# A change to a kernel

A Trainium2 kernel in Tile for eight cores. Each change is traced through the code before it is run; then its result is given, and at the end why.

## The inputs

From the reference program:

~~~python
D_MODEL = 1024
BATCH = 1
SEQ = 256
DEPTH = 2
N_MIXERS = 2
N_SSM_LAYERS = (DEPTH + 1) // 2
N_ATTN_LAYERS = DEPTH // 2
SSM_WIDTH = D_MODEL
SSM_GROUP = 16
SSM_GROUPS = SSM_WIDTH // SSM_GROUP
SSM_STATE = 64
DT_MIN = 1e-3
DT_MAX = 1e-1
HEAD_DIM = 128
N_HEADS = D_MODEL // HEAD_DIM
ATTN_WIDTH = N_HEADS * HEAD_DIM
ROT_DIM = HEAD_DIM // 4
ROPE_THETA = 500000.0
MOBA_BLOCK = 256
MOBA_TOPK = 3
Q_CHUNK = 128
NORM_EPS = 1e-6
kernel_name = "hybrid_s5_moba_interleaved"
~~~

The reference program's inputs, by name, type and shape, before any split over the cores:

~~~text
x: bfloat16 [1, 256, 1024]
norm_g: bfloat16 [2, 1024]
ssm_w_in: bfloat16 [1, 1024, 2048]
ssm_a_re: bfloat16 [1, 64, 64]
ssm_a_im: bfloat16 [1, 64, 64]
ssm_log_dt: bfloat16 [1, 64]
ssm_b_re: bfloat16 [1, 64, 64, 16]
ssm_b_im: bfloat16 [1, 64, 64, 16]
ssm_c_re: bfloat16 [1, 64, 16, 64]
ssm_c_im: bfloat16 [1, 64, 16, 64]
ssm_d: bfloat16 [1, 1024]
ssm_w_glu: bfloat16 [1, 1024, 1024]
ssm_b_glu: bfloat16 [1, 1024]
ssm_w_out: bfloat16 [1, 1024, 1024]
attn_w_in: bfloat16 [1, 1024, 4096]
attn_q_gain: bfloat16 [1, 128]
attn_k_gain: bfloat16 [1, 128]
attn_w_out: bfloat16 [1, 1024, 1024]
~~~

## The kernel

This version passes the check below.

~~~python
import math
from concourse import mybir
import concourse.bass as bass
A = mybir.AluOpType
AF = mybir.ActivationFunctionType
F32 = mybir.dt.float32
BF = mybir.dt.bfloat16
HF = mybir.dt.float16
I32 = mybir.dt.int32
X = mybir.AxisListType.X
EPS = 1e-6
MAGIC = 12582912.0
TWO_PI = 6.2831845
T = 4
NCH = 256 // T
HC = NCH // 2
NP = T + 1
def input_shard_spec():
    S = ("core_a", "core_b", "hbm")
    return {
        "x": (None, None, S),
        "norm_g": (None, S),
        "ssm_a_re": (None, S, None),
        "ssm_a_im": (None, S, None),
        "ssm_log_dt": (None, S),
        "ssm_b_re": (None, S, None, None),
        "ssm_b_im": (None, S, None, None),
        "ssm_c_re": (None, S, None, None),
        "ssm_c_im": (None, S, None, None),
        "ssm_d": (None, S),
        "ssm_w_glu": (None, None, S),
        "ssm_b_glu": (None, S),
        "ssm_w_out": (None, None, S),
        "attn_w_out": (None, None, S),
    }
def bc(ap, axis, shape):
    return ap.unsqueeze(axis).broadcast_to(shape)
def kernel(tc, ins, outs):
    nc = tc.nc
    V, S, G, PE, SY = nc.vector, nc.scalar, nc.gpsimd, nc.tensor, nc.sync
    out = outs[0]
    D = mybir.DependencyInfo(mybir.DependencyClass.Sync, mybir.DependencyReason.DATA)
    with tc.sbuf_pool(name="sb", bufs=1) as sb, tc.psum_pool(name="ps", bufs=1) as pp:
        def st(name, shape, dt=F32):
            return sb.tile(shape, dt, name=name)
        def pt(name, shape, tag, dt=F32):
            return pp.tile(shape, dt, name=name, tag="b%d" % tag)
        def ex(name, dt=HF):
            return [st(name + str(b), [128, 8, 128], dt) for b in range(2)]
        x_all, y_all, y2_all, h_all, o_all, f_all = ex("x_all"), ex("y_all"), ex("y2_all"), ex("h_all"), ex("o_all"), ex("f_all", BF)
        ssx_all = st("ssx_all", [128, 8, 2])
        ssh_all = [st("ssh_all%d" % b, [128, 8, 1]) for b in range(2)]
        shared = [t[:] for t in x_all + y_all + y2_all + h_all + o_all + f_all + ssh_all] + [ssx_all[:]]
        with tc.manual_schedule(), tc.collective(replica_groups=[list(range(8))], sems=15, shared_outs=shared) as cc:
            seq = [0]
            def gather(dst, src, repeat="R p f -> S p R f", sizes=None):
                n = seq[0]
                seq[0] += 1
                cc.remote_dma_broadcast_einops(dst, src, remote_sem=cc.sems[n], repeat=repeat, sizes=sizes)
                trig = cc.last_trigger
                cc.wait_inc(cc.sems[n], 16, acquire=[dst])
                return trig
            def gather_rows(dst, src):
                return gather(dst, src, "R (q k) f -> S (R q) k f", {"k": 8})
            def after(ins_, trg):
                tc.add_manual_dep(ins_.ins, trg.ins.name, D, reason="after send")
            def groups4(name):
                return ins[name][0].rearrange("(i g) p -> (g p) i", g=2)
            ldt, mk = st("ldt", [1, 8], BF), st("mk", [1, 2, 128], BF)
            x_nat = st("x_nat", [128, 2, 128], BF)
            ng = st("ng", [128, 2], BF)
            lib, lrb = st("lib", [128, 4], BF), st("lrb", [128, 4], BF)
            Bn = [st("Bn%d" % r, [128, 4, 16], BF) for r in range(2)]
            def load_b(eng, r):
                eng.dma_start(out=Bn[r][:], in_=ins["ssm_b_im" if r else "ssm_b_re"][0].rearrange("(i g) p c -> (g p) i c", g=2))
            S.preload_act_table_set("exp_and_others")
            SY.dma_start(out=ldt[:], in_=ins["ssm_log_dt"][:, :])
            SY.dma_start(out=lrb[:], in_=groups4("ssm_a_re"))
            SY.dma_start(out=lib[:], in_=groups4("ssm_a_im"))
            SY.dma_start(out=x_nat[:], in_=ins["x"][0].rearrange("(b p) n -> p b n", p=128))
            SY.dma_start(out=ng[:], in_=ins["norm_g"].rearrange("l p -> p l"))
            load_b(SY, 1)
            load_b(SY, 0)
            pid = SY.partition_id()
            spid = S.partition_id()
            w_u, w_z = ([st("w_%s%d" % (n, j), [128, 4, 128], BF) for j in range(2)] for n in "uz")
            wsrc = ins["ssm_w_in"][0].rearrange("(p k) (h n) -> p h k n", p=128, h=2)
            def load_win(t, h, j):
                e, n = (SY, pid) if h else (S, spid)
                return e.dma_start(out=t[j][:], in_=wsrc[:, h, 4 * j:4 * j + 4, bass.ds(n * 128, 128)])
            Cn = [st("Cn%d" % r, [128, 64], BF) for r in range(2)]
            wrm = st("wrm", [128, 512], BF)
            V.memset(wrm[:], 0.0)
            ident, idh = st("ident", [128, 128], BF), st("idh", [128, 128], HF)
            V.memset(ident[:], 1.0)
            rfi, pos, pcol = st("rfi", [128, 16]), st("pos", [128, 2]), st("pcol", [128, 2], I32)
            cst, rf = st("cst", [128, 16]), st("rf", [128, 16])
            V.memset(cst[:, 9:10], -math.log(2 * math.pi))
            V.memset(mk[:], 0.0)
            for g in range(2):
                V.memset(mk[:, g, 64 * g:64 * g + 64], 1.0)
            kmp, kmr = st("kmp", [128, NP]), st("kmr", [128, NCH])
            G.affine_select(out=ident[:], in_=ident[:], compare_op=A.is_equal, fill=0.0, base=0,
                            pattern=[[-1, 128]], channel_multiplier=1)
            G.iota(rfi[:], pattern=[[1, 16]], base=0, channel_multiplier=0, allow_small_or_imprecise_dtypes=True)
            G.iota(pos[:], pattern=[[128, 2]], base=0, channel_multiplier=1, allow_small_or_imprecise_dtypes=True)
            G.iota(kmp[:], pattern=[[1, NP]], base=0, channel_multiplier=0, allow_small_or_imprecise_dtypes=True)
            G.iota(kmr[:], pattern=[[T, NCH]], base=0, channel_multiplier=0, allow_small_or_imprecise_dtypes=True)
            G.iota(pcol[:, 0:1], pattern=[[0, 1]], base=0, channel_multiplier=1)
            for r, n in ((0, "ssm_c_re"), (1, "ssm_c_im")):
                G.dma_start(out=Cn[r][:], in_=ins[n][0].rearrange("g c p -> (g c) p"))
            S.activation(rf[:], rfi[:], AF.Exp, scale=-math.log(500000.0) / 16.0, bias=cst[:, 9:10])
            load_win(w_u, 0, 0)
            ra, rt = st("ra", [128, 2, 2, 16]), st("rt", [128, 2, 16])
            for b in range(2):
                S.activation(ra[:, 1, b], rf[:], AF.Copy, scale=pos[:, b:b + 1])
            V.memset(cst[:, 4:8], -0.5)
            V.memset(cst[:, 8:9], math.pi / 2)
            V.memset(cst[:, 10:11], EPS / 2)
            W = [st("W%d" % r, [128, T, 4, 2, 16], BF) for r in range(2)]
            tb = [st("tb%d" % b, [128, 2, 128], HF) for b in range(2)]
            cmask = st("cmask", [128, 128], BF)
            Vt = st("Vt", [128, T, 2, 4, 2, 16], BF)
            Kl = st("Kl", [128, T, 32], BF)
            MT = st("MT", [128, 2, 4, NCH])
            Q = [st("Q%d" % j, [128, 2, 4, NCH + 2], BF) for j in range(2)]
            mag = st("mag", [128, NP, 4])
            V.memset(Vt[:], 0.0)
            V.tensor_copy(idh[:], ident[:])
            for r in range(2):
                V.memset(W[r][:], 0.0)
            def warm(t, n):
                for _ in range(n):
                    PE.matmul(t[:], wrm[:, 0:128], wrm[:], start=True, stop=True)
            def bank(name, tag, n):
                t = pt(name, [128, 512], tag)
                warm(t, n)
                return t[:, 0:128]
            for j in range(2):
                V.memset(Q[j][:, :, :, 0:2], 0.0)
            pmask = st("pmask", [128, 2])
            V.tensor_scalar(pcol[:, 1:2], pcol[:, 0:1], 4, 1, op0=A.logical_shift_right, op1=A.bitwise_and)
            V.tensor_copy(pmask[:, 1:2], pcol[:, 1:2])
            V.tensor_scalar(pmask[:, 0:1], pmask[:, 1:2], -1.0, 1.0, op0=A.mult, op1=A.add)
            dt_, dtp, phi, t0, t1, den, rden, ivr, ivi = (st("sm%d" % j, [128, 4])[:] for j in range(9))
            u_ps = [pt("u_ps%d" % b, [128, 512], 4 + b) for b in range(2)]
            warm(u_ps[0], 2)
            xt_ps = pt("xt_ps", [128, 2, 128], 0, BF)
            dt_ps = pt("dt_ps", [128, 4], 1)
            xg = [st("xg%d" % b, [128, 128], HF) for b in range(2)]
            ssx = st("ssx", [128, 2])
            scr, scr2 = st("scr", [128, 128], BF), st("scr2", [128, 128], BF)
            for g in range(2):
                PE.matmul(dt_ps[:], mk[:, g], ldt[:].rearrange("o (i g) -> o g i", g=2)[:, g], start=(g == 0), stop=(g == 1))
            S.activation(dt_, dt_ps[:], AF.Exp)
            S.activation(dtp, dt_ps[:], AF.Exp, bias=cst[:, 9:10])
            load_win(w_u, 0, 1)
            db, bg = st("db", [128, 1], BF), st("bg", [128, 1], BF)
            SY.dma_start(out=db[:], in_=ins["ssm_d"].rearrange("l p -> p l"))
            SY.dma_start(out=bg[:], in_=ins["ssm_b_glu"].rearrange("l p -> p l"))
            warm(u_ps[0], 3)
            for b in range(2):
                PE.transpose(xt_ps[:, b], x_nat[:, b], ident[:])
            rs0, rs0b = st("rs0", [128, 4]), st("rs0b", [128, 2])
            angp, angpt = st("angp", [128, 2, NP, 4]), st("angpt", [128, NP, 4])
            angr, angrt = st("angr", [128, 2, 4, NCH]), st("angrt", [128, 4, NCH])
            abp, klr = st("abp", [128, 2, NP, 4]), st("klr", [128, NP, 4])
            rotb = st("rotb", [128, 3, 4, NCH], BF)
            rcs = st("rcs", [128, 2, 2, 16])
            shp = [128, NP, 4]
            V.tensor_tensor(klr[:], bc(lrb[:], 1, shp), bc(kmp[:], 2, shp), op=A.mult)
            V.tensor_tensor(den, lrb[:], lrb[:], op=A.mult)
            V.tensor_tensor(klr[:], klr[:], bc(dt_, 1, shp), op=A.mult)
            S.activation(mag[:], klr[:], AF.Exp)
            S.preload_act_table_set("trig_and_small")
            V.tensor_tensor(phi, lib[:], dtp, op=A.mult)
            V.tensor_tensor(t1, lib[:], lib[:], op=A.mult)
            V.tensor_tensor(angp[:, 1], bc(phi, 1, shp), bc(kmp[:], 2, shp), op=A.mult)
            V.tensor_scalar(t0, phi, MAGIC, MAGIC, op0=A.add, op1=A.subtract)
            V.tensor_tensor(den, den, t1, op=A.add)
            V.tensor_scalar(angpt[:], angp[:, 1], MAGIC, MAGIC, op0=A.add, op1=A.subtract)
            V.tensor_tensor(phi, phi, t0, op=A.subtract)
            G.tensor_tensor(angr[:, 1], bc(phi, 2, [128, 4, NCH]), bc(kmr[:], 1, [128, 4, NCH]), op=A.mult)
            for b, sc in enumerate((scr, scr2)):
                V.scalar_tensor_tensor(sc[:], x_nat[:, b], 1.0 / 1024, x_nat[:, b], op0=A.mult, op1=A.mult, accum_out=ssx[:, b:b + 1])
            ngf = st("ngf", [128, 1])
            G.tensor_copy(ngf[:], ng[:, 1:2])
            trig = gather(ssx_all[:], ssx[:])
            V.tensor_tensor(angp[:, 1], angp[:, 1], angpt[:], op=A.subtract)
            V.reciprocal(rden, den)
            V.tensor_scalar(rt[:], ra[:, 1], MAGIC, MAGIC, op0=A.add, op1=A.subtract)
            V.scalar_tensor_tensor(angp[:, 0], angp[:, 1], -1.0, angp[:, 1], op0=A.mult, op1=A.max)
            for b in range(2):
                V.tensor_scalar(xg[b][:], xt_ps[:, b], ng[:, 0:1], None, op0=A.mult)
            V.tensor_tensor(ivr, lrb[:], rden, op=A.mult)
            V.tensor_tensor(ivi, lib[:], rden, op=A.mult)
            V.tensor_tensor(ra[:, 1], ra[:, 1], rt[:], op=A.subtract)
            mgr, mgi = st("mgr", [128, NP, 4]), st("mgi", [128, NP, 4])
            V.tensor_tensor(mgr[:], mag[:], bc(ivr, 1, [128, NP, 4]), op=A.mult)
            V.tensor_tensor(mgi[:], mag[:], bc(ivi, 1, [128, NP, 4]), op=A.mult)
            gather_rows(x_all[0][:], xg[0][:])
            gather_rows(x_all[1][:], xg[1][:])
            for j in range(2):
                after(load_win(w_z, 1, j), trig)
            w_glu, w_out, w_ao = (st(n, [128, 8, 128], BF) for n in ("w_glu", "w_out", "w_ao"))
            w_at = [st("w_at%d" % q, [128, 8, 2, 128], BF) for q in range(2)]
            asrc = ins["attn_w_in"][0].rearrange("(p k) (q n) -> p q k n", p=128, q=4)
            def load_wat(q, k0=0, k1=8):
                return SY.dma_start(out=w_at[q // 2][:, k0:k1, q % 2], in_=asrc[:, q, k0:k1, bass.ds(pid * 128, 128)])
            SY.dma_start(out=w_glu[:], in_=ins["ssm_w_glu"][0].rearrange("(p k) n -> p k n", p=128))
            gb = st("gb", [128, 2, 128], BF)
            SY.dma_start(out=gb[:, 0], in_=ins["attn_q_gain"][:, :].broadcast_to([128, 128]))
            SY.dma_start(out=gb[:, 1], in_=ins["attn_k_gain"][:, :].broadcast_to([128, 128]))
            SY.dma_start(out=w_out[:], in_=ins["ssm_w_out"][0].rearrange("(p k) n -> p k n", p=128))
            load_wat(0)
            load_wat(1)
            load_wat(2)
            def sincos(dst, ang):
                S.activation(ang[:, 0], ang[:, 1], AF.Abs)
                S.activation(dst[:, 1], ang[:, 1], AF.Sin, scale=TWO_PI)
                S.activation(dst[:, 0], ang[:, 0], AF.Sin, scale=-TWO_PI, bias=cst[:, 8:9])
            S.activation(abp[:, 1], angp[:, 1], AF.Sin, scale=TWO_PI)
            S.activation(abp[:, 0], angp[:, 0], AF.Sin, scale=-TWO_PI, bias=cst[:, 8:9])
            f1, f2, sF = (st(n, [128, 2, NP, 4]) for n in ("f1", "f2", "sF"))
            Fk = [st("Fk%d" % r, [128, T, 4], BF) for r in range(2)]
            shF = [128, 2, NP, 4]
            V.tensor_tensor(f1[:], abp[:], bc(mgr[:], 1, shF), op=A.mult)
            V.tensor_tensor(f2[:], abp[:], bc(mgi[:], 1, shF), op=A.mult)
            V.tensor_reduce(rs0[:, 0:2], ssx_all[:].rearrange("p r b -> p b r"), axis=X, op=A.add)
            V.tensor_tensor(sF[:, 0], f1[:, 0], f2[:, 1], op=A.add)
            V.tensor_tensor(sF[:, 1], f1[:, 1], f2[:, 0], op=A.subtract)
            V.tensor_scalar(rs0b[:], rs0[:, 0:2], EPS, None, op0=A.add)
            G.tensor_tensor(rs0[:, 2:4], rs0b[:], cst[:, 4:6], op=A.pow)
            for r in range(2):
                V.tensor_tensor(Fk[r][:], sF[:, r, 1:], sF[:, r, 0:T], op=A.subtract)
            shW = [128, T, 4, 16]
            wt = [st("wt%d" % j, shW, BF) for j in range(4)]
            Bb = [bc(Bn[r][:], 1, shW) for r in range(2)]
            Fb = [bc(Fk[r][:], 3, shW) for r in range(2)]
            def wcomb(r, op):
                for g in range(2):
                    P0 = slice(64 * g, 64 * g + 64)
                    V.tensor_tensor(W[r][P0, :, :, g], wt[2 * r][P0], wt[2 * r + 1][P0], op=op)
            G.tensor_tensor(wt[2][:], Bb[1], Fb[0], op=A.mult)
            V.tensor_tensor(wt[0][:], Bb[0], Fb[0], op=A.mult)
            V.tensor_tensor(wt[1][:], Bb[1], Fb[1], op=A.mult)
            V.tensor_scalar(angrt[:], angr[:, 1], MAGIC, MAGIC, op0=A.add, op1=A.subtract)
            wcomb(0, A.subtract)
            V.tensor_tensor(wt[3][:], Bb[0], Fb[1], op=A.mult)
            wcomb(1, A.add)
            G.tensor_tensor(angr[:, 1], angr[:, 1], angrt[:], op=A.subtract)
            u_n = [st("u_n%d" % b, [128, 128], HF) for b in range(2)]
            uT = st("uT", [128, NCH, T], HF)
            W_ps = [pt("W_ps%d" % r, [128, T, 128], 2 + r, BF) for r in range(2)]
            Wt = [st("Wt%d" % r, [128, T, 128], BF) for r in range(2)]
            uT_ps = [pt("uT_ps%d" % b, [128, 128], 1 if b else 7, HF) for b in range(2)]
            def proj(b):
                for k in range(8):
                    PE.matmul(u_ps[b][:, 0:128], x_all[b][:, k], w_u[k // 4][:, k % 4], start=(k == 0), stop=(k == 7))
            def unorm(b):
                S.activation(u_n[b][:], u_ps[b][:, 0:128], AF.Copy, scale=rs0[:, 2 + b:3 + b])
            def utrans(b):
                PE.transpose(uT_ps[b][:], u_n[b][:], idh[:])
            def ucopy(b):
                S.copy(uT[:, HC * b:HC * b + HC].rearrange("p j t -> p (j t)"), uT_ps[b][:])
            def wtrans(r):
                for k in range(T):
                    PE.transpose(W_ps[r][:, k], W[r][:, k].rearrange("p i g c -> p (i g c)"), ident[:])
            Cm = [st("Cm%d" % r, [128, 2, 64], BF) for r in range(2)]
            C_ps = pt("C_ps", [128, 2, 4, 2, 16], 6, BF)
            Cc = [st("Cc%d" % r, [128, 4, 16], BF) for r in range(3)]
            def cmask2(r):
                for g in range(2):
                    S.activation(Cm[r][:, g], Cn[r][:], AF.Copy, scale=pmask[:, g:g + 1])
            cmask2(0)
            cmask2(1)
            xg2 = st("xg2", [128, 2, 128])
            S.activation(xg2[:], xt_ps[:], AF.Copy, scale=ngf[:])
            warm(u_ps[0], 8)
            proj(0)
            unorm(0)
            for r in range(2):
                PE.transpose(C_ps[:, r].rearrange("p i g c -> p (i g c)"), Cm[r][:].rearrange("p g q -> p (g q)"), ident[:])
            for r in range(2):
                for g in range(2):
                    P0 = slice(64 * g, 64 * g + 64)
                    S.copy(Cc[r][P0], C_ps[P0, r, :, g])
            for g in range(2):
                P0 = slice(64 * g, 64 * g + 64)
                S.activation(Cc[2][P0], C_ps[P0, 0, :, g], AF.Copy, scale=-1.0)
            proj(1)
            unorm(1)
            utrans(0)
            wtrans(0)
            utrans(1)
            wtrans(1)
            ucopy(0)
            sincos(rcs, ra)
            ucopy(1)
            sincos(rotb, angr)
            V.tensor_tensor(abp[:], abp[:], bc(mag[:], 1, [128, 2, NP, 4]), op=A.mult)
            V.tensor_copy(Wt[0][:], W_ps[0][:])
            V.tensor_copy(Wt[1][:], W_ps[1][:])
            shV = [128, T, 4, 16]
            vt = [st("vt%d" % j, shV, BF) for j in range(4)]
            Ab = [bc(abp[:, r, 1:], 3, shV) for r in range(2)]
            Cb = [bc(Cc[r][:], 1, shV) for r in range(3)]
            dbf, dd, hb, zh = st("dbf", [128, 1]), st("dd", [128, 128], BF), st("hb", [128, 1]), st("zh", [128, 2])
            G.tensor_copy(dbf[:], db[:])
            G.tensor_scalar(zh[:], rs0[:, 2:4], 0.5, None, op0=A.mult)
            G.tensor_scalar(hb[:], bg[:], 0.5, None, op0=A.mult)
            for r in (1, 0):
                E = G if r else V
                E.tensor_tensor(vt[2 * r][:], Cb[r], Ab[0], op=A.mult)
                E.tensor_tensor(vt[2 * r + 1][:], Cb[1 + r], Ab[1], op=A.mult)
                for g in range(2):
                    P0 = slice(64 * g, 64 * g + 64)
                    G.tensor_tensor(Vt[P0, :, r, :, g], vt[3 if r else 0][P0], vt[2 if r else 1][P0], op=A.subtract)
            Xp = [pt("Xp%d" % i, [128, 2, NCH], (0, 4, 5, 2)[i]) for i in range(4)]
            for r in range(2):
                for t in range(T):
                    for i in range(4):
                        R = slice(32 * i, 32 * i + 32)
                        PE.matmul(Xp[i][:, r], Wt[r][R, T - 1 - t], uT[R, :, t], start=(t == 0), stop=(t == T - 1),
                                  tile_position=(32 * i, 0))
            Pt = [st("Pt%d" % r, [128, 4, NCH], BF) for r in range(2)]
            rr = st("rr", [128, 2, 2, 4, NCH], BF)
            Xs = st("Xs", [128, 2, 2, NCH], BF)
            for i in range(2):
                S.copy(Xs[:, :, i], Xp[i][:])
            for n, src, o in ((1, Xp[3][:], 3), (1, Xp[2][:], 2), (2, Xs[:].rearrange("p r i j -> p r (i j)"), 0)):
                shp = [128, 2, 2, n * NCH]
                V.tensor_tensor(rr[:, :, :, o:o + n].rearrange("p c r i j -> p c r (i j)"), bc(src, 1, shp),
                                bc(rotb[:, 0:2, o:o + n].rearrange("p c i j -> p c (i j)"), 2, shp), op=A.mult)
            S.copy(MT[:], mag[:, T].unsqueeze(1).unsqueeze(3).broadcast_to([128, 2, 4, NCH]))
            C0 = st("C0", [128, 2, 4, 2, 16], BF)
            S.copy(C0[:, 0], C_ps[:, 0])
            S.activation(C0[:, 1], C_ps[:, 1], AF.Copy, scale=-1.0)
            S.activation(rotb[:, 2], angr[:, 1], AF.Sin, scale=-TWO_PI)
            V.memset(MT[:, :, :, 0:1], 0.0)
            V.tensor_tensor(Pt[0][:], rr[:, 0, 0], rr[:, 1, 1], op=A.add)
            V.tensor_tensor(Pt[1][:], rr[:, 0, 1], rr[:, 1, 0], op=A.subtract)
            Rs = [st("Rs%d" % r, [128, 4, NCH], BF) for r in range(2)]
            for r in range(2):
                V.tensor_tensor_scan(Rs[r][:].rearrange("p i j -> p (i j)"), MT[:, r].rearrange("p i j -> p (i j)"),
                                     Pt[r][:].rearrange("p i j -> p (i j)"), initial=0.0, op0=A.mult, op1=A.add)
            for r in range(2):
                V.tensor_tensor(Q[0][:, r, :, 2:], Rs[r][:], rotb[:, 0], op=A.mult)
                V.tensor_tensor(Q[1][:, r, :, 2:], Rs[r][:], rotb[:, 1 + r], op=A.mult)
            z_ps = [pt("z_ps%d" % b, [128, 128], 7 if b else 1) for b in range(2)]
            zt, sz = ([st(n + str(b), [128, 128], d) for b in range(2)] for n, d in (("zt", F32), ("sz", HF)))
            for b in range(2):
                for k in range(8):
                    PE.matmul(z_ps[b][:], x_all[b][:, k], w_z[k // 4][:, k % 4], start=(k == 0), stop=(k == 7))
            K_ps = pt("K_ps", [128, T, 32], 6)
            for i in range(4):
                R = slice(32 * i, 32 * i + 32)
                for k in range(T):
                    for r in range(2):
                        PE.matmul(K_ps[R, k], W[r][:, k, i].rearrange("p g c -> p (g c)"), C0[:, r, i].rearrange("p g c -> p (g c)"),
                                  start=(r == 0), stop=(r == 1), tile_position=(0, 32 * i))
            S.activation(dd[:], ident[:], AF.Copy, scale=dbf[:])
            S.copy(Kl[:], K_ps[:])
            S.preload_act_table_set("gelu_apprx_tanh_and_others")
            for b in range(2):
                G.memset(tb[b][:], 0.0)
            G.memset(cmask[:], 0.0)
            G.affine_select(out=cmask[:], in_=cmask[:], compare_op=A.is_ge, fill=-1e30, base=0,
                            pattern=[[-1, 128]], channel_multiplier=1)
            y_ps = [bank("y_ps%d" % b, 3 + b, (1 - b) * 3).rearrange("p (j t) -> p j t", t=T) for b in range(2)]
            for b in range(2):
                S.activation(zt[b][:], z_ps[b][:], AF.Tanh, scale=zh[:, b:b + 1])
            yT = [st("yT%d" % b, [128, 128], HF) for b in range(2)]
            for b in range(2):
                J = slice(HC * b, HC * b + HC)
                PE.matmul(y_ps[b][:], dd[:], uT[:, J], start=True, stop=False)
                for k in range(T):
                    for i in range(4):
                        R = slice(32 * i, 32 * i + 32)
                        PE.matmul(y_ps[b][R, :, k:T], Kl[R, k], uT[R, J, 0:T - k], start=False, stop=False,
                                  tile_position=(32 * i, 32 * i))
            for n, (r, q) in enumerate(((0, Q[0][:, 0]), (1, Q[1][:, 0]), (1, Q[0][:, 1]), (0, Q[1][:, 1]))):
                for b in range(2):
                    for t in range(T):
                        for i in range(4):
                            R = slice(32 * i, 32 * i + 32)
                            PE.matmul(y_ps[b][R, :, t], Vt[:, t, r, i].rearrange("p g c -> p (g c)"),
                                      q[:, i, 1 + HC * b:1 + HC * b + HC],
                                      start=False, stop=(n == 3 and t == T - 1), tile_position=(0, 32 * i))
            for b in range(2):
                act = S.activation(yT[b][:], y_ps[b][:].rearrange("p j t -> p (j t)"), AF.Gelu_apprx_tanh)
                gather_rows(y_all[b][:], yT[b][:])
            after(load_wat(3, 0, 4), act)
            ctab, stab = st("ctab", [128, 2, 2, 128]), st("stab", [128, 2, 2, 2, 16])
            for b in range(2):
                for h in range(2):
                    shp = [128, 2, 16]
                    G.tensor_tensor(ctab[:, b, :, 16 * h:16 * h + 16], gb[:, :, 16 * h:16 * h + 16], bc(rcs[:, 0, b], 1, shp), op=A.mult)
                    G.tensor_tensor(stab[:, b, :, h], gb[:, :, 16 - 16 * h:32 - 16 * h], bc(rcs[:, 1, b], 1, shp), op=A.mult)
            G.tensor_scalar(stab[:, :, :, 0], stab[:, :, :, 0], -1.0, None, op0=A.mult)
            for b in range(2):
                G.tensor_copy(ctab[:, b, :, 32:], gb[:, :, 32:])
            sT_ps = pt("sT_ps", [128, 2, 128], 2, HF)
            szT = st("szT", [128, 2, 128], HF)
            wz = [st("wz%d" % b, [128, 128]) for b in range(2)]
            for b in range(2):
                V.tensor_scalar(zt[b][:], zt[b][:], 1.0, rs0[:, 2 + b:3 + b], op0=A.add, op1=A.mult)
                V.tensor_tensor(sz[b][:], z_ps[b][:], zt[b][:], op=A.mult)
                PE.transpose(sT_ps[:, b], sz[b][:], idh[:])
            S.activation(szT[:], sT_ps[:], AF.Copy, scale=0.25)
            for b in range(2):
                V.tensor_tensor(wz[b][:], yT[b][:], szT[:, b], op=A.mult)
            g_ps = [bank("g_ps%d" % b, 5 * b, (1 - b) * 3) for b in range(2)]
            th, y2 = ([st(n + str(b), [128, 128], d) for b in range(2)] for n, d in (("th", F32), ("y2", HF)))
            for b in range(2):
                for k in range(8):
                    PE.matmul(g_ps[b][:], w_glu[:, k], y_all[b][:, k], start=(k == 0), stop=(k == 7))
                act = S.activation(th[b][:], g_ps[b][:], AF.Tanh, scale=0.5, bias=hb[:])
                V.scalar_tensor_tensor(y2[b][:], th[b][:], 1.0, wz[b][:], op0=A.add, op1=A.mult)
                gather_rows(y2_all[b][:], y2[b][:])
            after(load_wat(3, 4, 8), act)
            S.preload_act_table_set("exp_and_others")
            h_ps = [bank("h_ps%d" % b, 6 - 4 * b, (1 - b) * 5) for b in range(2)]
            hn_ps = [pt("hn_ps%d" % b, [128, 128], 3 + b) for b in range(2)]
            hg = [st("hg%d" % b, [128, 128], HF) for b in range(2)]
            h_nat = [st("h_nat%d" % b, [128, 128]) for b in range(2)]
            ssh = [st("ssh%d" % b, [128, 1]) for b in range(2)]
            def hT(b):
                for k in range(8):
                    PE.matmul(h_ps[b][:], w_out[:, k], y2_all[b][:, k], start=(k == 0), stop=(k == 7))
                V.scalar_tensor_tensor(hg[b][:], h_ps[b][:], ng[:, 1:2], xg2[:, b], op0=A.mult, op1=A.add)
                gather_rows(h_all[b][:], hg[b][:])
            def hN(b):
                for k in range(8):
                    PE.matmul(hn_ps[b][:], y2_all[b][:, k], w_out[:, k], start=(k == 0), stop=(k == 7))
            def hS(b):
                V.tensor_tensor(h_nat[b][:], hn_ps[b][:], x_nat[:, b], op=A.add)
                S.activation(scr[:], h_nat[b][:], AF.Square, accum_out=ssh[b][:])
                gather(ssh_all[b][:], ssh[b][:])
            hT(0)
            hN(0)
            hS(0)
            hT(1)
            hN(1)
            hS(1)
            def two(name, shape, dt=F32):
                return [st(name + str(b), shape, dt) for b in range(2)]
            k_ps = [pt("k_ps%d" % b, [128, 128], (1, 0)[b]) for b in range(2)]
            q_ps = [pt("q_ps%d" % b, [128, 128], (7, 5)[b]) for b in range(2)]
            vz_ps = [[None, None], [None, None]]
            mx, nm, lsum, rl, rv = (two(n, [128, 1]) for n in ("mx", "nm", "lsum", "rl", "rv"))
            pin, pw = st("pin", [128, 6]), st("pw", [128, 6])
            def col(t, j):
                return t[:, j:j + 1]
            rq, rk, hf = ([col(pw, j) for j in js] for js in ((2, 4), (0, 3), (1, 5)))
            m4 = [col(pin, 1), col(pin, 5)]
            ss = st("ss", [128, 6])
            ms = two("ms", [128, 8])
            sqs = [two("sqs%d" % b, [128, 128], BF) for b in range(2)]
            raw, dg = two("raw", [128, 2, 128], HF), two("dg", [128, 128], HF)
            qkT = two("qkT", [128, 2, 128], HF)
            vn, zt2, zu2, sz2 = two("vn", [128, 128], HF), two("zt2", [128, 128]), two("zu2", [128, 128]), two("sz2", [128, 128], HF)
            p = two("p", [128, 256], HF)
            szT2 = two("szT2", [128, 128], HF)
            pT = two("pT", [128, 2, 128], HF)
            oz = two("oz", [128, 128], HF)
            fin = two("fin", [128, 128], BF)
            s_ps = [None, None]
            def mmk(b):
                for k in range(8):
                    PE.matmul(k_ps[b][:], h_all[b][:, k], w_at[0][:, k, 1], start=(k == 0), stop=(k == 7))
            def mmq(b):
                for k in range(8):
                    PE.matmul(q_ps[b][:], h_all[b][:, k], w_at[0][:, k, 0], start=(k == 0), stop=(k == 7))
            def mmv(b, j, k0=0, k1=8):
                for k in range(k0, k1):
                    PE.matmul(vz_ps[b][j][:], h_all[b][:, k], w_at[1][:, k, j], start=(k == 0), stop=(k == 7))
            def stats(b):
                S.activation(ms[b][:], ssh_all[b][:, :, 0], AF.Identity, scale=1.0 / 256, bias=cst[:, 10:11], accum_out=m4[b])
            def square(b, j):
                c = (2, 4)[b] if j == 0 else (0, 3)[b]
                return S.activation(sqs[b][j][:], (k_ps if j else q_ps)[b][:], AF.Square, accum_out=col(ss, c))
            def norm(b, j):
                c = (2, 4)[b] if j == 0 else (0, 3)[b]
                V.scalar_tensor_tensor(col(pin, c), m4[b], 32 * EPS, col(ss, c), op0=A.mult, op1=A.add)
            def powers(j):
                G.tensor_tensor(pw[:, j:j + 2], pin[:, j:j + 2], cst[:, 4:6], op=A.pow)
            def rope(b, j, parts=(0, 1)):
                src = (k_ps if j else q_ps)[b]
                if 0 in parts:
                    V.tensor_tensor(raw[b][:, j], src[:], ctab[:, b, j], op=A.mult)
                if 1 in parts:
                    V.tensor_tensor(tb[b][:, j, 0:32].rearrange("p (h e) -> p h e", h=2), src[:, 0:32].rearrange("p (h e) -> p h e", h=2)[:, ::-1], stab[:, b, j], op=A.mult)
            def kdiag(b):
                V.tensor_scalar(dg[b][:], idh[:], rk[b], 128.0 ** 0.5, op0=A.mult, op1=A.mult)
            def trans(b, j):
                t = pt("t_ps%d%d" % (b, j), [128, 128], 3 + j)
                m = dg[b] if j else idh
                PE.matmul(t[:], raw[b][:, j], m[:], start=True, stop=False)
                PE.matmul(t[:], tb[b][:, j], m[:], start=False, stop=True)
                S.copy(qkT[b][:, j], t[:])
            def vgate(b):
                S.activation(vn[b][:], vz_ps[b][0][:], AF.Copy, scale=rv[b][:])
            def rvs(b):
                G.tensor_scalar(rv[b][:], hf[b], 2.0, None, op0=A.mult)
            def zgate(b):
                S.activation(zt2[b][:], vz_ps[b][1][:], AF.Tanh, scale=hf[b])
                G.tensor_scalar(zu2[b][:], zt2[b][:], 1.0, hf[b], op0=A.add, op1=A.mult)
            def recl(b):
                V.reciprocal(rl[b][:], lsum[b][:])
            def ztrans(b):
                if b:
                    V.tensor_scalar(dg[0][:], idh[:], rl[b][:], None, op0=A.mult)
                else:
                    V.scalar_tensor_tensor(sz2[b][:], zu2[b][:], rl[b][:], vz_ps[b][1][:], op0=A.mult, op1=A.mult)
            def ztrans2(b):
                zT_ps[b] = pt("zT_ps%d" % b, [128, 128], (6, 2)[b], F32 if b else HF)
                if b:
                    PE.matmul(zT_ps[b][:], sz2[b][:], dg[0][:], start=True, stop=True)
                else:
                    PE.transpose(zT_ps[b][:], sz2[b][:], idh[:])
                (S.copy if b else V.tensor_copy)(szT2[b][:], zT_ps[b][:])
            def scores(b):
                n = 128 * (b + 1)
                s_ps[b] = pt("s_ps%d" % b, [128, 256], 1 - b)
                if b:
                    PE.matmul(s_ps[b][:, 0:128], qkT[b][:, 0], qkT[0][:, 1], start=True, stop=True)
                PE.matmul(s_ps[b][:, n - 128:n], ident[:], cmask[:], start=True, stop=False)
                PE.matmul(s_ps[b][:, n - 128:n], qkT[b][:, 0], qkT[b][:, 1], start=False, stop=True)
                V.tensor_reduce(mx[b][:], s_ps[b][:, 0:n], axis=X, op=A.max)
            def rownm(b):
                V.tensor_scalar(nm[b][:], mx[b][:], rq[b], -1.0, op0=A.mult, op1=A.mult)
            def expo(b):
                n = 128 * (b + 1)
                S.activation(p[b][:, 0:n], s_ps[b][:, 0:n], AF.Exp, scale=rq[b], bias=nm[b][:], accum_out=lsum[b][:])
            def soft(b):
                pT_ps = pt("pT_ps%d" % b, [128, 2, 128], 3 + b, HF)
                for kb in range(b + 1):
                    PE.transpose(pT_ps[:, kb], p[b][:, 128 * kb:128 * kb + 128], idh[:])
                if b:
                    S.copy(pT[b][:], pT_ps[:])
                else:
                    V.tensor_copy(pT[b][:, 0:1], pT_ps[:, 0:1])
            o_ps, zT_ps = [None, None], [None, None]
            def outbank(b, n):
                o_ps[b] = bank("o_ps%d" % b, (7, 5)[b], n)
            def outmm(b):
                for kb in range(b + 1):
                    PE.matmul(o_ps[b][:], vn[kb][:], pT[b][:, kb], start=(kb == 0), stop=(kb == b))
            def outgate(b):
                V.tensor_tensor(oz[b][:], o_ps[b][:], szT2[b][:], op=A.mult)
                gather_rows(o_all[b][:], oz[b][:])
            mmk(0)
            stats(0)
            square(0, 1)
            mmq(0)
            norm(0, 1)
            powers(0)
            rope(0, 1)
            square(0, 0)
            mmk(1)
            norm(0, 0)
            stats(1)
            act = square(1, 1)
            after(SY.dma_start(out=w_ao[:], in_=ins["attn_w_out"][0].rearrange("(p k) n -> p k n", p=128)), act)
            mmq(1)
            rope(0, 0)
            rope(1, 1, (0,))
            norm(1, 1)
            powers(2)
            square(1, 0)
            rope(1, 1, (1,))
            kdiag(0)
            rvs(0)
            vz_ps[0][1] = pt("z_ps20", [128, 128], 6)
            mmv(0, 1)
            rope(1, 0)
            norm(1, 0)
            powers(4)
            kdiag(1)
            trans(0, 0)
            trans(0, 1)
            vz_ps[1][1] = pt("z_ps21", [128, 128], 2)
            mmv(1, 1, 0, 4)
            trans(1, 0)
            scores(0)
            rownm(0)
            trans(1, 1)
            zgate(0)
            mmv(1, 1, 4, 8)
            scores(1)
            expo(0)
            zgate(1)
            rvs(1)
            recl(0)
            rownm(1)
            vz_ps[0][0] = pt("v_ps20", [128, 128], 7)
            mmv(0, 0)
            vgate(0)
            expo(1)
            ztrans(0)
            soft(0)
            vz_ps[1][0] = pt("v_ps21", [128, 128], 5)
            mmv(1, 0)
            V.tensor_tensor(sz2[1][:], vz_ps[1][1][:], zu2[1][:], op=A.mult)
            vgate(1)
            ztrans2(0)
            outbank(0, 0)
            outmm(0)
            soft(1)
            recl(1)
            ztrans(1)
            outgate(0)
            outbank(1, 1)
            ztrans2(1)
            outmm(1)
            outgate(1)
            for b in range(2):
                f_ps = bank("f_ps%d" % b, 1 - b, (3, 1)[b])
                for k in range(8):
                    PE.matmul(f_ps[:], o_all[b][:, k], w_ao[:, k], start=(k == 0), stop=(k == 7))
                V.tensor_tensor(fin[b][:], f_ps[:], h_nat[b][:], op=A.add)
                gather(f_all[b][:], fin[b][:])
                SY.dma_start(out=out[0, 128 * b:128 * b + 128, :], in_=f_all[b][:].rearrange("p r n -> p (r n)"))
~~~

## The check

Each version is built for the chip and then run in the instruction-level simulator with its race detector on. The run must end, and the outputs must be finite and agree with the reference within bounds. A version can fail by a data race, a semaphore race, a deadlock, NaN or inf, wrong values, a read of memory that it has not written, or a refusal by the build. The simulator fills memory that was never written with NaN and refuses most reads of bytes that still belong to an earlier tile. Tile gives a tile its slot at its first write; tiles of one tag take their slots in the order in which the code first writes them, while other ready work may be reordered; a deadlock over slots is found when the kernel is built.

## Change 1, to the kernel above

~~~diff
--- before.py
+++ after.py
@@ -155,9 +155,6 @@
             S.activation(dt_, dt_ps[:], AF.Exp)
             S.activation(dtp, dt_ps[:], AF.Exp, bias=cst[:, 9:10])
             load_win(w_u, 0, 1)
-            db, bg = st("db", [128, 1], BF), st("bg", [128, 1], BF)
-            SY.dma_start(out=db[:], in_=ins["ssm_d"].rearrange("l p -> p l"))
-            SY.dma_start(out=bg[:], in_=ins["ssm_b_glu"].rearrange("l p -> p l"))
             warm(u_ps[0], 3)
             for b in range(2):
                 PE.transpose(xt_ps[:, b], x_nat[:, b], ident[:])
@@ -180,21 +177,19 @@
             V.tensor_tensor(den, den, t1, op=A.add)
             V.tensor_scalar(angpt[:], angp[:, 1], MAGIC, MAGIC, op0=A.add, op1=A.subtract)
             V.tensor_tensor(phi, phi, t0, op=A.subtract)
-            G.tensor_tensor(angr[:, 1], bc(phi, 2, [128, 4, NCH]), bc(kmr[:], 1, [128, 4, NCH]), op=A.mult)
             for b, sc in enumerate((scr, scr2)):
                 V.scalar_tensor_tensor(sc[:], x_nat[:, b], 1.0 / 1024, x_nat[:, b], op0=A.mult, op1=A.mult, accum_out=ssx[:, b:b + 1])
             ngf = st("ngf", [128, 1])
             G.tensor_copy(ngf[:], ng[:, 1:2])
             trig = gather(ssx_all[:], ssx[:])
+            G.tensor_tensor(angr[:, 1], bc(phi, 2, [128, 4, NCH]), bc(kmr[:], 1, [128, 4, NCH]), op=A.mult)
             V.tensor_tensor(angp[:, 1], angp[:, 1], angpt[:], op=A.subtract)
             V.reciprocal(rden, den)
-            V.tensor_scalar(rt[:], ra[:, 1], MAGIC, MAGIC, op0=A.add, op1=A.subtract)
             V.scalar_tensor_tensor(angp[:, 0], angp[:, 1], -1.0, angp[:, 1], op0=A.mult, op1=A.max)
             for b in range(2):
                 V.tensor_scalar(xg[b][:], xt_ps[:, b], ng[:, 0:1], None, op0=A.mult)
             V.tensor_tensor(ivr, lrb[:], rden, op=A.mult)
             V.tensor_tensor(ivi, lib[:], rden, op=A.mult)
-            V.tensor_tensor(ra[:, 1], ra[:, 1], rt[:], op=A.subtract)
             mgr, mgi = st("mgr", [128, NP, 4]), st("mgi", [128, NP, 4])
             V.tensor_tensor(mgr[:], mag[:], bc(ivr, 1, [128, NP, 4]), op=A.mult)
             V.tensor_tensor(mgi[:], mag[:], bc(ivi, 1, [128, NP, 4]), op=A.mult)
@@ -202,6 +197,9 @@
             gather_rows(x_all[1][:], xg[1][:])
             for j in range(2):
                 after(load_win(w_z, 1, j), trig)
+            db, bg = st("db", [128, 1], BF), st("bg", [128, 1], BF)
+            SY.dma_start(out=db[:], in_=ins["ssm_d"].rearrange("l p -> p l"))
+            SY.dma_start(out=bg[:], in_=ins["ssm_b_glu"].rearrange("l p -> p l"))
             w_glu, w_out, w_ao = (st(n, [128, 8, 128], BF) for n in ("w_glu", "w_out", "w_ao"))
             w_at = [st("w_at%d" % q, [128, 8, 2, 128], BF) for q in range(2)]
             asrc = ins["attn_w_in"][0].rearrange("(p k) (q n) -> p q k n", p=128, q=4)
@@ -224,6 +222,7 @@
             f1, f2, sF = (st(n, [128, 2, NP, 4]) for n in ("f1", "f2", "sF"))
             Fk = [st("Fk%d" % r, [128, T, 4], BF) for r in range(2)]
             shF = [128, 2, NP, 4]
+            G.tensor_scalar(angrt[:], angr[:, 1], MAGIC, MAGIC, op0=A.add, op1=A.subtract)
             V.tensor_tensor(f1[:], abp[:], bc(mgr[:], 1, shF), op=A.mult)
             V.tensor_tensor(f2[:], abp[:], bc(mgi[:], 1, shF), op=A.mult)
             V.tensor_reduce(rs0[:, 0:2], ssx_all[:].rearrange("p r b -> p b r"), axis=X, op=A.add)
@@ -244,11 +243,12 @@
             G.tensor_tensor(wt[2][:], Bb[1], Fb[0], op=A.mult)
             V.tensor_tensor(wt[0][:], Bb[0], Fb[0], op=A.mult)
             V.tensor_tensor(wt[1][:], Bb[1], Fb[1], op=A.mult)
-            V.tensor_scalar(angrt[:], angr[:, 1], MAGIC, MAGIC, op0=A.add, op1=A.subtract)
+            V.tensor_tensor(wt[3][:], Bb[0], Fb[1], op=A.mult)
             wcomb(0, A.subtract)
-            V.tensor_tensor(wt[3][:], Bb[0], Fb[1], op=A.mult)
             wcomb(1, A.add)
             G.tensor_tensor(angr[:, 1], angr[:, 1], angrt[:], op=A.subtract)
+            G.tensor_scalar(rt[:], ra[:, 1], MAGIC, MAGIC, op0=A.add, op1=A.subtract)
+            G.tensor_tensor(ra[:, 1], ra[:, 1], rt[:], op=A.subtract)
             u_n = [st("u_n%d" % b, [128, 128], HF) for b in range(2)]
             uT = st("uT", [128, NCH, T], HF)
             W_ps = [pt("W_ps%d" % r, [128, T, 128], 2 + r, BF) for r in range(2)]
@@ -276,11 +276,14 @@
             cmask2(1)
             xg2 = st("xg2", [128, 2, 128])
             S.activation(xg2[:], xt_ps[:], AF.Copy, scale=ngf[:])
+            S.copy(MT[:], mag[:, T].unsqueeze(1).unsqueeze(3).broadcast_to([128, 2, 4, NCH]))
             warm(u_ps[0], 8)
             proj(0)
             unorm(0)
             for r in range(2):
                 PE.transpose(C_ps[:, r].rearrange("p i g c -> p (i g c)"), Cm[r][:].rearrange("p g q -> p (g q)"), ident[:])
+            proj(1)
+            unorm(1)
             for r in range(2):
                 for g in range(2):
                     P0 = slice(64 * g, 64 * g + 64)
@@ -288,17 +291,15 @@
             for g in range(2):
                 P0 = slice(64 * g, 64 * g + 64)
                 S.activation(Cc[2][P0], C_ps[P0, 0, :, g], AF.Copy, scale=-1.0)
-            proj(1)
-            unorm(1)
             utrans(0)
+            utrans(1)
             wtrans(0)
-            utrans(1)
             wtrans(1)
             ucopy(0)
-            sincos(rcs, ra)
             ucopy(1)
             sincos(rotb, angr)
             V.tensor_tensor(abp[:], abp[:], bc(mag[:], 1, [128, 2, NP, 4]), op=A.mult)
+            V.memset(MT[:, :, :, 0:1], 0.0)
             V.tensor_copy(Wt[0][:], W_ps[0][:])
             V.tensor_copy(Wt[1][:], W_ps[1][:])
             shV = [128, T, 4, 16]
@@ -306,16 +307,17 @@
             Ab = [bc(abp[:, r, 1:], 3, shV) for r in range(2)]
             Cb = [bc(Cc[r][:], 1, shV) for r in range(3)]
             dbf, dd, hb, zh = st("dbf", [128, 1]), st("dd", [128, 128], BF), st("hb", [128, 1]), st("zh", [128, 2])
-            G.tensor_copy(dbf[:], db[:])
-            G.tensor_scalar(zh[:], rs0[:, 2:4], 0.5, None, op0=A.mult)
-            G.tensor_scalar(hb[:], bg[:], 0.5, None, op0=A.mult)
             for r in (1, 0):
                 E = G if r else V
                 E.tensor_tensor(vt[2 * r][:], Cb[r], Ab[0], op=A.mult)
                 E.tensor_tensor(vt[2 * r + 1][:], Cb[1 + r], Ab[1], op=A.mult)
+                if r:
+                    G.tensor_copy(dbf[:], db[:])
                 for g in range(2):
                     P0 = slice(64 * g, 64 * g + 64)
                     G.tensor_tensor(Vt[P0, :, r, :, g], vt[3 if r else 0][P0], vt[2 if r else 1][P0], op=A.subtract)
+            G.tensor_scalar(zh[:], rs0[:, 2:4], 0.5, None, op0=A.mult)
+            G.tensor_scalar(hb[:], bg[:], 0.5, None, op0=A.mult)
             Xp = [pt("Xp%d" % i, [128, 2, NCH], (0, 4, 5, 2)[i]) for i in range(4)]
             for r in range(2):
                 for t in range(T):
@@ -332,12 +334,10 @@
                 shp = [128, 2, 2, n * NCH]
                 V.tensor_tensor(rr[:, :, :, o:o + n].rearrange("p c r i j -> p c r (i j)"), bc(src, 1, shp),
                                 bc(rotb[:, 0:2, o:o + n].rearrange("p c i j -> p c (i j)"), 2, shp), op=A.mult)
-            S.copy(MT[:], mag[:, T].unsqueeze(1).unsqueeze(3).broadcast_to([128, 2, 4, NCH]))
             C0 = st("C0", [128, 2, 4, 2, 16], BF)
             S.copy(C0[:, 0], C_ps[:, 0])
             S.activation(C0[:, 1], C_ps[:, 1], AF.Copy, scale=-1.0)
-            S.activation(rotb[:, 2], angr[:, 1], AF.Sin, scale=-TWO_PI)
-            V.memset(MT[:, :, :, 0:1], 0.0)
+            S.activation(dd[:], ident[:], AF.Copy, scale=dbf[:])
             V.tensor_tensor(Pt[0][:], rr[:, 0, 0], rr[:, 1, 1], op=A.add)
             V.tensor_tensor(Pt[1][:], rr[:, 0, 1], rr[:, 1, 0], op=A.subtract)
             Rs = [st("Rs%d" % r, [128, 4, NCH], BF) for r in range(2)]
@@ -359,8 +359,9 @@
                     for r in range(2):
                         PE.matmul(K_ps[R, k], W[r][:, k, i].rearrange("p g c -> p (g c)"), C0[:, r, i].rearrange("p g c -> p (g c)"),
                                   start=(r == 0), stop=(r == 1), tile_position=(0, 32 * i))
-            S.activation(dd[:], ident[:], AF.Copy, scale=dbf[:])
+            sincos(rcs, ra)
             S.copy(Kl[:], K_ps[:])
+            S.activation(rotb[:, 2], angr[:, 1], AF.Sin, scale=-TWO_PI)
             S.preload_act_table_set("gelu_apprx_tanh_and_others")
             for b in range(2):
                 G.memset(tb[b][:], 0.0)
~~~

### Trace

1. Hunks in order.
 - The `db`/`bg` tiles and their SY loads leave their place beside `load_win(w_u, 0, 1)`.
 - The G multiply into `angr[:, 1]` moves behind `gather(ssx_all[:], ssx[:])`; the two V ops on `rt`/`ra` leave.
 - The `db`/`bg` loads return after the `w_z` loads.
 - The `angrt` rounding moves from V to G, ahead of `f1`.
 - `wt[3]` moves ahead of `wcomb(0, ...)`; the `rt`/`ra` ops return on G.
 - `S.copy(MT...)` moves up before `warm(u_ps[0], 8)`; `proj(1)`/`unorm(1)` move before the `Cc` copies.
 - `utrans(1)` precedes `wtrans(0)`; `sincos(rcs, ra)` leaves; the `MT` column memset moves up.
 - `dbf`, `zh`, `hb` are reordered on G.
 - The late `MT` copy and memset go; `dd` moves up; the `rotb[:, 2]` Sin leaves.
 - `sincos(rcs, ra)` and the `rotb[:, 2]` Sin return after the `K_ps` loop.

2. `db`/`bg`: first readers are `G.tensor_copy(dbf[:], db[:])` and `G.tensor_scalar(hb[:], bg[:], ...)`, both later in the text than the loads. `dbf` precedes `S.activation(dd[:], ...)`, and `hb` is read only by the Tanh over `g_ps`. Writers stay first, so Tile's tracked dependencies order them.

3. `angr`: is each value made before use? G multiplies `phi` by `kmr` into `angr[:, 1]`, G rounds into `angrt`, G subtracts, then `sincos(rotb, angr)` reads. `phi` is final after `V.tensor_tensor(phi, phi, t0, ...)`. All operands are SBUF fp32, so G's lack of a PSUM port is not touched. The add/subtract of MAGIC is the same fp32 arithmetic, VectorE and GPSIMD both computing elementwise in fp32.

4. `ra`: S writes `ra[:, 1, b]` early, G now reduces it by `rt`, and `sincos(rcs, ra)` comes after. The first reader of `rcs` is the `ctab` multiply, after the gelu preload. The trig set is still active when `sincos` runs, since the preload follows it. That chain holds.

5. `MT`: `mag` is written by the Exp before trig is loaded; `S.copy(MT...)` then writes all of `[128, 2, 4, 64]`, and the memset zeroes column 0 afterwards in text. Both precede the scans. The order copy, zero, scan is kept.

6. PSUM tags: `u_ps` 4 and 5, `xt_ps` 0, `C_ps` 6, `uT_ps` 7 and 1, `W_ps` 2 and 3. The swap of `utrans(1)` with `wtrans(0)` crosses tags 1 and 2, so first-write order within any one tag is unchanged. `dt_ps` in tag 1 was read by two Exps long before. `K_ps` in tag 6 is written after `C0` has read `C_ps`.

7. `wt[3]` ahead of `wcomb(0, ...)`: `wcomb(0)` reads `wt[0]` and `wt[1]`, `wcomb(1)` reads `wt[2]` and `wt[3]`; disjoint tiles, nothing to violate.

8. `rotb[:, 2]`: who writes it before it is read? The tile is `[128, 3, 4, NCH]`. `sincos(rotb, angr)` writes `dst[:, 1]` and `dst[:, 0]` only. The reader is `V.tensor_tensor(Q[1][:, r, :, 2:], Rs[r][:], rotb[:, 1 + r], op=A.mult)`.
 - Trip r=0 reads `rotb[:, 1]`, which was written.
 - Trip r=1, the last, reads `rotb[:, 2]`, 4×64 bf16 per partition.
 - The only writer, `S.activation(rotb[:, 2], angr[:, 1], AF.Sin, scale=-TWO_PI)`, now stands after `z_ps`, the `K_ps` loop and `S.copy(Kl...)`, all of which follow the Q loop.

9. Could reordering repair that? Dependencies follow text order, so the late Sin becomes a write after the V read; it must wait for that read. No other line touches `rotb[:, 2]`: the `rr` products read `rotb[:, 0:2]`. The pool has bufs=1 and each SBUF tile its own name, so this third plane has never been written under this name.

10. Consequence: the r=1 multiply reads bytes that nothing has written. Such bytes are NaN-filled, so `Q[1][:, 1, :, 2:]` would be NaN and would reach `y_ps` through the `(0, Q[1][:, 1])` term. The read of unwritten memory comes first, any NaN output later.

11. Weighing: steps 2 to 7 hold up. Step 8 is certain on every schedule, because the single writer is behind its reader and tied behind it. The expected first report is the read of never-written memory at the Q multiply; NaN is the alternative label for the same fault.

Verdict before the run: it reads memory that it has not written, or goes out of bounds (chance of passing: 3 in 100).

### Result

The version read memory that it had not written, or went out of bounds.

~~~text
concourse.bass_interp.WorkerFailure: Worker process crashed during simulation: 1 (exit code 1), 2 (exit code 1), 3 (exit code 1), 4 (exit code 1), 5 (exit code 1), 6 (exit code 1), 7 (exit code 1), 8 (exit code 1)
Worker 1 raised RuntimeError: Attempt to read data for sbuf tensor rotb_238 (id: 81) accessed memory that's uninitialized
(The other workers' errors are in this exception's `raised`, and on stderr.)
~~~

## Trying a fix

Step 8 found this fault: the uninitialized sbuf tensor `rotb_238` that Worker 1 reports is `rotb`, whose plane 2 the r=1 multiply into `Q[1]` reads before the moved Sin writes it. The repair has to put that writer ahead of the Q loop; beside the `C0` copies, `angr[:, 1]` is final and the trig set is active.

~~~diff
--- before.py
+++ after.py
@@ -338,4 +338,5 @@
             S.copy(C0[:, 0], C_ps[:, 0])
             S.activation(C0[:, 1], C_ps[:, 1], AF.Copy, scale=-1.0)
+            S.activation(rotb[:, 2], angr[:, 1], AF.Sin, scale=-TWO_PI)
             S.activation(dd[:], ident[:], AF.Copy, scale=dbf[:])
             V.tensor_tensor(Pt[0][:], rr[:, 0, 0], rr[:, 1, 1], op=A.add)
@@ -362,5 +363,4 @@
             sincos(rcs, ra)
             S.copy(Kl[:], K_ps[:])
-            S.activation(rotb[:, 2], angr[:, 1], AF.Sin, scale=-TWO_PI)
             S.preload_act_table_set("gelu_apprx_tanh_and_others")
             for b in range(2):
~~~

Plane 2 of `rotb` is now written before both trips of the Q loop, so Tile makes the r=1 multiply wait for it. No tile, bank or semaphore is added. The Sin reads only `angr[:, 1]`, which G has finished, so no circular wait arises. The other moved writers, among them `MT`, `dbf`, `hb` and `rcs`, still precede their readers. A second fault hidden by the early crash is the main remaining risk, and it looks small. Chance of passing: 93 in 100.

The patched version passed the check.

The run confirms that with the Sin ahead of the Q loop the program passes the check; the patched version was not run on a chip. The patch cures the fault, since the r=1 multiply now depends on its writer. It gives up one part of the change, the late place of this Sin; `sincos(rcs, ra)` stays late. Directly behind `sincos(rotb, angr)` would be another place.

## Why change 1 failed

The deciding rule is that a read depends only on writes that stand before it in the text; a later write of the same bytes waits for the read and cannot supply it. It comes from the code's order and the message. Before the change, the Sin stood ahead of the Q loop.

A chip would be harmed: the code multiplies by whatever plane 2 holds, and `Q[1][:, 1]` goes into `y_ps`. The chip's values are not run.

The trace in hindsight. The forecast before the first run was right. Steps 8 and 9 decided it, and both hold. The message confirms the tile and the kind of fault; it does not show the NaN spread of step 10, because the run stopped at the read. Recounted, 4×64 bf16 elements per partition is right, as `NCH` is 256/4. Step 6's claim on tags 1 and 2 holds. The patched version passed with the other moves of the change in place, so none of them hid a second fault that this check reports.

To carry over. When a write to one plane of a tile is moved later, find every reader of that plane, including those that reach it through a loop index such as `1 + r`, and check that each still follows the write in the text.
